# A change to a kernel

A Trainium2 kernel in Tile. Each change is traced through the code before it is run; then its result is given, and at the end why.

## The inputs

From the reference program:

~~~python
D_MODEL = 1024
BATCH = 1
SEQ = 256
DEPTH = 4
DEC_BATCH = 8
DEC_SEQ = 1
PAST_LEN = 2048
PAGE_SIZE = 128
N_MIXERS = 4
N_A = (DEPTH + 3) // 4
N_B = (DEPTH + 2) // 4
N_C = (DEPTH + 1) // 4
N_D = DEPTH // 4
D_FF = 4 * D_MODEL
NORM_EPS = 1e-6
RWKV_HEAD = 64
RWKV_H = D_MODEL // RWKV_HEAD
RWKV_LORA_W = 64
RWKV_LORA_A = 64
RWKV_LORA_G = 160
RWKV_GN_EPS = 64e-5
GLA_H = 4
GLA_DK_TOT = D_MODEL // 2
GLA_DV_TOT = D_MODEL
GLA_DK = GLA_DK_TOT // GLA_H
GLA_DV = GLA_DV_TOT // GLA_H
GLA_LR = 16
GLA_NORMALIZER = 16.0
GLA_CHUNK = 64
GLA_NORM_EPS = 1e-5
CONV_W = 3
POOL_WINDOWS = (2, 4, 8, 16)
POOL_G = D_MODEL // len(POOL_WINDOWS)
POOL_BUF = max(POOL_WINDOWS) - 1
kernel_name = 'hybrid_rwkv7_gla_conv_pool_decoder_step'
~~~

The reference program's inputs, by name, type and shape:

~~~text
x_prompt: float32 [1, 256, 1024]
x_sample: float32 [8, 1, 1024]
state_rwkv_wkv: float32 [1, 8, 16, 64, 64]
state_rwkv_shift: float32 [1, 8, 1024]
state_gla: float32 [1, 8, 4, 128, 256]
state_conv: float32 [1, 8, 2, 1024]
state_pool: float32 [1, 8, 15, 1024]
norm_mix: float32 [4, 1024]
norm_ffn: float32 [4, 1024]
norm_final: float32 [1024]
ffn_up: float32 [4, 1024, 4096]
ffn_down: float32 [4, 4096, 1024]
rwkv_mu: float32 [1, 6, 1024]
rwkv_w_rkv: float32 [1, 3, 1024, 1024]
rwkv_w0: float32 [1, 1024]
rwkv_w1: float32 [1, 1024, 64]
rwkv_w2: float32 [1, 64, 1024]
rwkv_a0: float32 [1, 1024]
rwkv_a1: float32 [1, 1024, 64]
rwkv_a2: float32 [1, 64, 1024]
rwkv_g1: float32 [1, 1024, 160]
rwkv_g2: float32 [1, 160, 1024]
rwkv_k_k: float32 [1, 1024]
rwkv_k_a: float32 [1, 1024]
rwkv_r_k: float32 [1, 16, 64]
rwkv_ln_w: float32 [1, 1024]
rwkv_ln_b: float32 [1, 1024]
rwkv_wo: float32 [1, 1024, 1024]
gla_w_in: float32 [1, 1024, 3088]
gla_w_gk2: float32 [1, 16, 512]
gla_b_gk: float32 [1, 512]
gla_norm: float32 [1, 256]
gla_wo: float32 [1, 1024, 1024]
conv_w_in: float32 [1, 1024, 3072]
conv_w: float32 [1, 3, 1024]
conv_wo: float32 [1, 1024, 1024]
pool_w: float32 [1, 4, 256, 256]
pool_scale: float32 [1, 1024]
~~~

## The kernel

This version passes the check below. Parts that the changes do not touch are left out, as marked.

~~~python
from contextlib import ExitStack
import numpy as np
import concourse.bass as bass
import concourse.tile as tile
from concourse import mybir
F32 = mybir.dt.float32
F32R = mybir.dt.float32r
AF = mybir.ActivationFunctionType
ALU = mybir.AluOpType
AX = mybir.AxisListType
PSUM = bass.MemoryType.PSUM
NT = 264
NP = 256
NS = 8
D = 1024
# ... lines 16 to 24 left out
def make_consts():
# ... lines 26 to 35 left out
    same = tau // 64 == t // 64
    step = -np.exp(np.float64(-0.5))
# ... lines 38 to 52 left out
class K:
    def __init__(self, ctx, tc, I, O):
        self.tc, self.nc, self.I, self.O = tc, tc.nc, I, O
        nc = self.nc
        def pool(name, bufs, **kw):
            return ctx.enter_context(tc.tile_pool(name=name, bufs=bufs, **kw))
        self.cp = pool("cst", 1)
        self.res = pool("res", 1)
        self.php = pool("ph", 1)
        self.wr = pool("wr", 3)
        self.wh = pool("wh", 3)
        self.tmp = pool("tmp", 17)
        self.slabp = pool("slab", 32)
        self.ps = pool("ps", 4, space=PSUM)
# ... lines 67 to 74 left out
        self.eps6 = self.cp.tile([128, 1], F32, name="eps6")
        nc.vector.memset(self.eps6, 1e-6)
        self.eps5 = self.cp.tile([128, 1], F32, name="eps5")
        nc.vector.memset(self.eps5, 1e-5)
        self.epsg = self.cp.tile([128, 1], F32, name="epsg")
        nc.vector.memset(self.epsg, 64e-5)
    def C(self, name):
        return self.cix[name]
    def phase_consts(self, names, after=None):
# ... lines 84 to 88 left out
    def P(self, name, m):
        i = PIX[name]
        return self.prm[:, i, m:m + 1]
    def slab(self, shape, name, dt=F32):
        return self.slabp.tile(shape, dt, name=name, tag="slab")
    def t(self, name, shape=None, dt=F32, bufs=None):
        return self.tmp.tile(shape or [128, NT], dt, name=name, tag="t")
    def bank(self, name="ps", tag="ps"):
        return self.ps.tile([128, 512], F32, name=name, tag=tag)
    def load(self, out, src, after=None):
        i = self.nc.sync.dma_start(out, src)
        if after is not None:
            self.queue_after(i, after)
        return i
    def queue_after(self, i, after):
        self.tc.add_manual_dep(i.ins, after.ins.name,
                               mybir.DependencyInfo(mybir.DependencyClass.NoSync, mybir.DependencyReason.DATA),
                               reason="issue order")
        return i
    def act_set(self, name, after=()):
        i = self.nc.scalar.preload_act_table_set(name)
        for x in after:
            self.queue_after(i, x)
        return i
    def new_x(self):
        h = [self.slab([128, 4, NT], "xh", F32R) for _ in range(2)]
        l = [self.slab([128, 4, NT], "xl", F32R) for _ in range(2)]
        return h, l
    @staticmethod
    def at(x, m):
        return x[m // 4][:, m % 4, :]
    def split(self, X, m, x):
        nc = self.nc
        h, l = self.at(X[0], m), self.at(X[1], m)
        nc.scalar.copy(h, x)
        nc.vector.tensor_tensor(l, x, h.bitcast(F32), op=ALU.subtract)
# ... lines 125 to 134 stand in the diff
        l = self.wh.tile(shape, F32R, name="wlo", tag="wlo")
        nc.scalar.copy(h, w)
        nc.vector.tensor_tensor(l, w, h.bitcast(F32), op=ALU.subtract)
        return h, l
    def mm3(self, acc, h, l, xh, xl, first, last):
        mm = self.nc.tensor.matmul
        mm(acc, h, xh, start=first, stop=False)
        mm(acc, h, xl, start=False, stop=False)
        mm(acc, l, xh, start=False, stop=last)
# ... lines 144 to 151 stand in the diff
                    cs = slice(mi * 128, (mi + 1) * 128)
                    self.mm3(accs[mi][:, :NT], h[:, kk, cs], l[:, kk, cs], self.at(X[0], k), self.at(X[1], k), k == 0, k == 7)
        for mi in range(2):
            evac(mi, accs[mi][:, :NT])
    def wo_proj(self, W, X, nk, evac):
        for half in range(2):
            accs = [self.bank("dacc", ("acc", "ps")[half]) for _ in range(4)]
            nch = nk // 2
            for kc in range(nch):
                h, l = self.wload(W[kc * 256:(kc + 1) * 256, half * 512:(half + 1) * 512]
                                  .rearrange("(k p) c -> p k c", p=128), [128, 2, 512])
                def one(kk, mi):
                    k = kc * 2 + kk
                    cs = slice(mi * 128, (mi + 1) * 128)
                    self.mm3(accs[mi][:, :NT], h[:, kk, cs], l[:, kk, cs], self.at(X[0], k), self.at(X[1], k), k == 0, k == nk - 1)
                for mi in range(4):
                    for kk in range(2):
                        one(kk, mi)
            for mi in range(4):
                evac(half * 4 + mi, accs[mi][:, :NT])
    def ss_new(self):
        return self.t("ss", bufs=2)
    def ss_add(self, ss, m, x):
        nc = self.nc
        sq = self.t("sq")
        nc.scalar.activation(sq, x, AF.Square)
        if m == 0:
            nc.gpsimd.tensor_copy(ss, sq)
        else:
            nc.gpsimd.tensor_tensor(ss, ss, sq, op=ALU.add)
    def norm_prep(self, m, ss, gname, X):
        nc = self.nc
        x = self.hT[:, m, :]
        self.ss_add(ss, m, x)
        g, h, l = self.P(gname, m), self.at(X[0], m), self.at(X[1], m)
        nc.scalar.activation(h, x, AF.Copy, scale=g)
        nc.vector.scalar_tensor_tensor(l, x, g, h.bitcast(F32), op0=ALU.mult, op1=ALU.subtract)
    def rsq(self, out, src, scale, eps, epsv, shape):
        nc = self.nc
        c, q = self.t("rsc", shape), self.t("rsq", shape)
        nc.scalar.activation(c, src, AF.Ln, scale=scale, bias=eps)
        nc.scalar.activation(c, c, AF.Exp, scale=-0.5)
        nc.vector.scalar_tensor_tensor(q, src, epsv / scale, c, op0=ALU.add, op1=ALU.mult)
        nc.vector.scalar_tensor_tensor(q, q, -0.5 * scale, c, op0=ALU.mult, op1=ALU.mult)
        return nc.vector.scalar_tensor_tensor(out, q, 1.5, c, op0=ALU.add, op1=ALU.mult)
    def rstd(self, ss, n=NT):
        nc = self.nc
        pp = self.bank("pss")
        nc.tensor.matmul(pp[:, :n], self.C("ones"), ss, start=True, stop=True)
        r = self.t("rstd")
        self.rs_ins = self.rsq(r, pp[:, :n], 1.0 / 1024, self.eps6, 1e-6, [128, NT])
        return r
    def resid(self, m, acc):
        self.nc.vector.tensor_tensor(self.hT[:, m, :], acc, self.hT[:, m, :], op=ALU.add)
    def ffn(self, li, ss, X, next_prep):
        nc = self.nc
        rs = self.rstd(ss)
        up, down = self.I["ffn_up"][li], self.I["ffn_down"][li]
        sh = [self.slab([128, 4, NT], "sh", F32R) for _ in range(8)]
        sl = [self.slab([128, 4, NT], "sl", F32R) for _ in range(8)]
        for pr in range(16):
            def evac(mi, acc, pr=pr):
                m = pr * 2 + mi
                t = self.t("ft")
                nc.vector.scalar_tensor_tensor(t, acc, 0.0, rs, op0=ALU.max, op1=ALU.mult)
                h, l = sh[m // 4][:, m % 4, :], sl[m // 4][:, m % 4, :]
                nc.scalar.activation(h, t, AF.Square)
                s = self.t("fs")
                nc.gpsimd.tensor_tensor(s, t, t, op=ALU.mult)
                nc.vector.tensor_tensor(l, s, h.bitcast(F32), op=ALU.subtract)
            self.proj_pair(up, pr * 256, X, evac)
# ... lines 223 to 226 left out
    def mixer_out(self, W, li, Y):
        ss, X = self.ss_new(), self.new_x()
        def evac(m, acc):
            self.resid(m, acc)
            self.norm_prep(m, ss, f"ffn{li}", X)
        self.wo_proj(W, Y, 8, evac)
        return ss, X
def rwkv_layer(k, rs, X):
    nc, I, O = k.nc, k.I, k.O
    mm, tr = nc.tensor.matmul, nc.tensor.transpose
    V, G, A = nc.vector, nc.gpsimd, nc.scalar
    eye = k.C("eye")
    LO, HI = slice(0, 64), slice(64, 128)
    OWN, OTH = (LO, HI), (HI, LO)
    at = k.at
    def two(name):
        return [k.slab([128, 4, NT], name) for _ in range(2)]
    def chunks(x):
        return x[:, :, :NP].rearrange("p m (c t) -> p m c t", c=4)
# ... lines 246 to 250 left out
    for i, n in enumerate(("w", "a")):
        k.load(wa[:, :, i], I[f"rwkv_{n}1"].rearrange("(k p) c -> p k c", p=128))
    k.load(w2[0:64, :], I["rwkv_w2"])
    k.load(w2[64:65, :], I["rwkv_w0"])
    k.load(a2[64:128, :], I["rwkv_a2"])
    ka1 = k.res.tile([128, 8], F32, name="ka1")
    V.tensor_scalar(ka1, k.prm[:, PIX["ka"], :], -1.0, 1.0, op0=ALU.mult, op1=ALU.add)
    for i, j in enumerate((1, 4)):
        mu = k.prm[:, PIX[f"mu{j}"], :].unsqueeze(2).to_broadcast([128, 8, 64])
        V.tensor_tensor(wam[:, :, i], wa[:, :, i], mu, op=ALU.mult)
    u = two("u")
    for m in range(8):
        V.scalar_tensor_tensor(at(u, m), k.hT[:, m, :], k.P("mix0", m), rs, op0=ALU.mult, op1=ALU.mult)
    du = two("du")
    so = k.res.tile([128, 8, 1 + NS], F32, name="shso")
    for a in range(2):
        U, W = u[a], du[a]
        G.tensor_tensor(W[:, :, 1:NP], U[:, :, 0:NP - 1], U[:, :, 1:NP], op=ALU.subtract)
        G.tensor_scalar(W[:, :, 0:1], U[:, :, 0:1], -1.0, None, op0=ALU.mult)
# ... lines 270 to 287 stand in the diff
    for m in range(8):
        mm(acc, wa[:, m].rearrange("p i c -> p (i c)"), at(u, m), start=(m == 0), stop=False)
    for m in range(8):
        mm(acc, wam[:, m].rearrange("p i c -> p (i c)"), at(du, m), start=False, stop=(m == 7))
    sig = [A.activation(hw[LO, :], acc[LO, :], AF.Tanh), A.copy(ha[HI, :], acc[HI, :])]
    sw = []
    for lo, n in ((0, 128), (128, 128), (256, NS)):
        s = k.slab([128, 1024], "sw")
        for half in range(2):
            cs = slice(half * 512, half * 512 + 512)
            z = k.bank("z")
            mm(z[:n, :], hw[0:65, lo:lo + n], w2[0:65, cs], start=True, stop=True)
            sig.append(A.activation(s[:n, cs], z[:n, :], AF.Sigmoid))
        sw.append(s)
    aT = two("aT")
    for m in range(8):
        acc = k.bank()[:, :NT]
        mm(acc, a2[HI, m * 128:(m + 1) * 128], ha[HI, :], start=True, stop=True)
        sig.append(A.activation(at(aT, m), acc, AF.Sigmoid, bias=k.P("a0", m)))
    Xk = xsplit(2)
    g1a, g1b = k.slab([128, 8, 128], "g1a"), k.slab([128, 8, 32], "g1b")
    g1v = I["rwkv_g1"].rearrange("(k p) c -> p k c", p=128)
    k.load(g1a, g1v[:, :, 0:128])
    k.load(g1b, g1v[:, :, 128:160])
# ... lines 312 to 353 stand in the diff
            mm(ps, k.C("blk"), sq[:, cs], start=True, stop=True)
            V.tensor_scalar(sq[:, cs], ps, 1e-24, 2.0 ** 20, op0=ALU.max, op1=ALU.mult)
        A.activation(c, sq, AF.Ln)
        A.activation(c, c, AF.Exp, scale=-0.5)
        V.scalar_tensor_tensor(sq, sq, -0.5, c, op0=ALU.mult, op1=ALU.mult)
        V.tensor_tensor(sq, sq, c, op=ALU.mult)
# ... lines 360 to 370 stand in the diff
            ak = AKa[a][cp] = k.slab([128, 2, 4, 2, 64], "AKa")
            for par in range(2):
                o = OWN[par]
                G.memset(ak[OTH[par], par], 0.0)
                V.tensor_tensor(ak[o, par, :, :, 1:64], kkc[o, :, cs, 1:64], Dcc[o, :, cs, 0:63], op=ALU.mult)
# ... lines 376 to 381 stand in the diff
                for mi in range(2):
                    for cc in range(2):
                        col = (mi * 2 + cc) * 128
                        mm(p[:, col:col + 128].rearrange("p (h t) -> p h t", h=2),
                           bk[:, mp * 2 + mi, cc].rearrange("p i t -> p (i t)"), ak[:, :, mp * 2 + mi, cc, :],
                           start=True, stop=True)
                pv = p.rearrange("p (m c h t) -> p h m c t", m=2, c=2, h=2)
                for par in range(2):
                    o, q = OWN[par], OTH[par]
                    A.copy(Xd[o, ms, cs, :], pv[o, par, :, :, 0:32])
                    A.copy(Xt[o, ms, cs, :], pv[o, par, :, :, 32:64])
# ... lines 393 to 418 stand in the diff
               rb[:, m % 2, c].rearrange("p h t -> p (h t)"), start=True, stop=True)
        for cp in range(2):
# ... lines 421 to 434 stand in the diff
                p = k.bank("pbt")
                bt = BK[a][cp][:, mp * 2:mp * 2 + 2].rearrange("p m c i t -> p (m c) (i t)")
                for u in range(4):
                    m, c = a * 4 + mp * 2 + u // 2, cp * 2 + u % 2
                    bd = k.t("bd", [128, 128])
# ... lines 440 to 507 stand in the diff
        for i in range(6):
            for h2 in range(2):
                mm(pvec[OWN[h2], i * 64:(i + 1) * 64], vec[:, i].rearrange("p m b -> p (m b)"), eye[:, OWN[h2]],
                   start=True, stop=True)
        late.append(A.copy(vt, pvec[:, :384].rearrange("p (i k) -> p i k", i=6)))
    def decode(qv):
        Ssrc, Sdst = [x.rearrange("b (m h) v k -> h m b (v k)", h=2) for x in (I["state_wkv"], O["wkv_s"])]
        def kb(i):
            return vt[:, i, :].unsqueeze(1).to_broadcast([128, 16, 64])
        def vb(x):
            return x.unsqueeze(2).to_broadcast([128, 16, 64])
        vs, es = slice(qv * 16, (qv + 1) * 16), slice(qv * 1024, (qv + 1) * 1024)
        S, T1 = k.slab([128, 16, 64], "wS"), k.slab([128, 16, 64], "wT1")
        for h2 in range(2):
            k.load(S[OWN[h2]].rearrange("p v k -> p (v k)"), Ssrc[h2][:, :, es], late[-1])
        V.tensor_tensor(T1, S, kb(0), op=ALU.mult)
        V.tensor_reduce(sav[:, vs], T1, axis=AX.X, op=ALU.add)
# ... lines 525 to 536 stand in the diff
            o = OWN[par]
# ... lines 538 to 545 stand in the diff
            XV[c][par] = k.slab([128, 8, 2, 64], "XV")
    def values(w):
        for a in range(2):
            p = k.bank("pvt")
            for mi in range(4):
                v, cs = vT[a][:, mi, :], slice(mi * 128, (mi + 1) * 128)
                if w == 0:
                    mm(p[HI, cs], v[:, 0:64], eye, start=True, stop=True)
                elif w == 4:
                    tr(p[LO, cs], v[:, 192:256], eye)
                else:
                    tr(p[:, cs], v[:, (w - 1) * 64:(w + 1) * 64], eye)
            pv = p.rearrange("p (m h v) -> p m h v", m=4, h=2)
            for par, c in ((0, w), (1, w - 1)):
                if 0 <= c < 4:
                    o = OTH[par]
                    dst = XV[c][par][o, a * 4:(a + 1) * 4]
# ... lines 563 to 605 stand in the diff
                for mi in range(4):
                    m = a * 4 + mi
# ... lines 608 to 637 stand in the diff
    W = I["gla_w_in"]
    mm, tr = nc.tensor.matmul, nc.tensor.transpose
    eye = k.C("eye")
    rs = k.rstd(ss)
    gc = k.phase_consts(GCONSTS, k.rs_ins)
    mskf = k.slab([128, len(LEVELS) + 1, 128], "gmask")
    k.load(mskf, I["gmask"], k.rs_ins)
    msk = mskf.bitcast(mybir.dt.uint32)
    raw = k.wr.tile([128, 8, 128], F32, name="wgl", tag="wraw")
    nc.vector.memset(raw, 0.0)
    k.load(raw[:, :, 0:16], W[:, 3072:3088].rearrange("(k p) c -> p k c", p=128))
    wg2 = k.slab([32, 512], "wg2")
    k.load(wg2[0:16, :], I["gla_w_gk2"], k.rs_ins)
    k.load(wg2[16:17, :], I["gla_b_gk"], k.rs_ins)
    h, l = k.wsplit(raw, [128, 8, 128])
    acc = k.bank()[:, :NT]
    for kk in range(8):
# ... lines 655 to 659 left out
    for lo, n in ((0, 128), (128, 128), (256, NS)):
# ... lines 661 to 670 left out
    for pr in range(2):
# ... lines 672 to 674 left out
    for pr in range(2):
        def ev_k(mi, acc):
# ... lines 677 to 741 left out
    for pr in range(4):
# ... lines 743 to 745 left out
        def ev_v(mi, acc):
# ... lines 747 to 758 left out
    for pr in range(4):
# ... lines 760 to 764 left out
            nc.vector.scalar_tensor_tensor(gs[m // 4][:, m % 4, :], gz, k.P("gnorm", m), sg, op0=ALU.mult, op1=ALU.mult)
# ... lines 766 to 769 left out
        for vt in range(2):
# ... lines 771 to 785 left out
    gate = cross
# ... lines 787 to 797 left out
    for b in range(NS):
        km = k.slab([NS, 512], "gkm")
        nc.scalar.activation(km, ks, AF.Copy, scale=eye[0:NS, b:b + 1])
        S = k.slab([128, 4, 256], "gSs")
        k.load(S, I["state_gla"][b].rearrange("h k v -> k h v"), gate)
        for hp in range(2):
# ... lines 804 to 808 left out
            for h2 in range(2):
                hd = hp * 2 + h2
                nc.vector.scalar_tensor_tensor(S[:, hd, :], S[:, hd, :], e[:, hd, b:b + 1], p[:, h2 * 256:(h2 + 1) * 256],
                                               op0=ALU.mult, op1=ALU.add)
        k.store(O["gla_s"][b].rearrange("h k v -> k h v"), S)
        for m in range(8):
            mm(po[:, m * NS + b:m * NS + b + 1], S[:, m // 2, (m % 2) * 128:(m % 2 + 1) * 128], qT[:, m // 2, NP + b:NP + b + 1],
               start=True, stop=True)
    for a in range(2):
        nc.vector.tensor_copy(oT[a][:, :, NP:], po[:, a * 4 * NS:(a + 1) * 4 * NS].rearrange("p (m b) -> p m b", m=4))
    Y = k.new_x()
    for hd in range(4):
        p = k.bank("gss")[:, :NT]
        for vt in range(2):
            sq = k.t("gsq")
            nc.scalar.activation(sq, oT[hd // 2][:, (hd % 2) * 2 + vt, :], AF.Square)
            mm(p, k.C("ones"), sq, start=(vt == 0), stop=(vt == 1))
        r = k.t("gr")
        k.rsq(r, p, 1.0 / 256, k.eps5, 1e-5, [128, NT])
        for vt in range(2):
            m = hd * 2 + vt
            y = k.t("gy")
            nc.vector.tensor_tensor(y, oT[m // 4][:, m % 4, :], r, op=ALU.mult)
            nc.vector.tensor_tensor(y, y, gs[m // 4][:, m % 4, :], op=ALU.mult)
            k.split(Y, m, y)
    return k.mixer_out(I["gla_wo"], 1, Y)
def conv_layer(k, ss, X):
    nc, I, O = k.nc, k.I, k.O
    rs = k.rstd(ss)
    st = k.res.tile([128, 8, 2, NS], F32, name="convst")
    k.load(st, I["convT"])
    so = k.res.tile([128, 8, 2 + 2 * NS], F32, name="convso")
    Y = k.new_x()
    W = I["conv_w_in"]
    for pr in range(4):
# ... lines 844 to 875 left out
def pool_layer(k, ss, X):
    nc, I, O = k.nc, k.I, k.O
# ... lines 878 to 881 left out
    pc = k.res.tile([128, 4, 16], F32, name="poolcnt")
# ... lines 883 to 889 left out
    us = k.res.tile([128, 8, NS], F32, name="poolus")
# ... lines 891 to 893 left out
    Xd = k.new_x()
    for gi in range(4):
        w = 2 << gi
        for mi in range(2):
            m = gi * 2 + mi
            U = k.t("pU", [128, 16 + NT], bufs=3)
# ... lines 900 to 905 left out
            for step in range(gi + 1):
                sh = 1 << step
                n = k.t("pS", [128, 16 + NT])
                lo = 2 * sh - 1
# ... lines 910 to 917 left out
        for mi in range(2):
# ... lines 919 to 924 left out
    X = k.new_x()
# ... lines 926 to 938 left out
def build(ctx, tc, I, O, layers=(0, 1, 2, 3)):
    k = K(ctx, tc, I, O)
    nc = k.nc
    ss, X = k.ss_new(), None
    def prep(li):
        if li in (1, 2):
            return lambda m: k.norm_prep(m, ss, f"mix{li}", X)
        return lambda m: k.ss_add(ss, m, k.hT[:, m, :])
    if layers[0] == 0:
        tbl = k.act_set("natural_log_exp_and_others")
        sq = [k.slab([128, 4, NT], "sq0") for _ in range(2)]
        for a in range(4):
            x, o = k.hT[:, 2 * a:2 * a + 2, :], sq[a // 2][:, a % 2 * 2:a % 2 * 2 + 2, :]
            if a % 2 == 0:
                k.queue_after(nc.scalar.activation(o, x, AF.Square), tbl)
            else:
                nc.vector.tensor_tensor(o, x, x, op=ALU.mult)
        for a in range(2):
            nc.vector.tensor_tensor(sq[a][:, 0:2], sq[a][:, 0:2], sq[a][:, 2:4], op=ALU.add)
        nc.vector.tensor_tensor(sq[0][:, 0:2], sq[0][:, 0:2], sq[1][:, 0:2], op=ALU.add)
        nc.vector.tensor_tensor(sq[0][:, 0], sq[0][:, 0], sq[0][:, 1], op=ALU.add)
        pp = k.bank("pss")
        nc.tensor.matmul(pp[:, :NT], k.C("ones"), sq[0][:, 0], start=True, stop=True)
        k.rsq(ss, pp[:, :NT], 1.0 / 1024, k.eps6, 1e-6, [128, NT])
    else:
        X = k.new_x() if layers[0] in (1, 2) else None
        for m in range(8):
            prep(layers[0])(m)
    for n, li in enumerate(layers):
        ss_f, X_f = LAYERS[li](k, ss, X)
        nxt = layers[n + 1] if n + 1 < len(layers) else None
        ss, X = k.ss_new(), (k.new_x() if nxt in (1, 2) else None)
        k.ffn(li, ss_f, X_f, prep(nxt))
    final(k, ss)
def _fm(a):
    return np.ascontiguousarray(a.reshape(a.shape[0], 8, 128).transpose(2, 1, 0))
def _un(a):
    return np.ascontiguousarray(a.transpose(2, 1, 0)).reshape(a.shape[2], 1024)
def layout(x):
    x = {n: np.asarray(v) for n, v in x.items()}
    I = {}
    I["xT"] = _fm(np.concatenate([x["x_prompt"][0], x["x_sample"][:, 0]], 0))
    rows = {"final": x["norm_final"], "pscale": x["pool_scale"][0]}
# ... lines 982 to 984 left out
    rows["gnorm"] = np.tile(x["gla_norm"][0], 4)
    rows.update({f"mu{j}": x["rwkv_mu"][0, j] for j in range(6)})
    rows.update(a0=x["rwkv_a0"][0], kk=x["rwkv_k_k"][0], ka=x["rwkv_k_a"][0], rk=x["rwkv_r_k"].reshape(D),
                lnw=x["rwkv_ln_w"][0], lnb=x["rwkv_ln_b"][0])
# ... lines 989 to 1008 left out
    pc = np.ones((4, 16), np.float32)
# ... lines 1010 to 1019 left out
def unlayout(o):
    y = _un(o["yT"])
    conv = o["convT"]
    cs = conv[:, :, 2:].reshape(128, 8, 2, NS).transpose(3, 2, 1, 0).reshape(1, NS, 2, D)
    cp = _un(conv[:, :, :2]).reshape(1, 1, 2, D)
    pp = _un(o["poolP"]).reshape(1, 1, 15, D)
    pS = o["poolS"].transpose(3, 2, 1, 0).reshape(1, NS, 15, D)
    return dict(y_prompt=y[:256][None], y_sample=y[256:][:, None], conv_prompt=cp, conv_sample=cs,
                pool_prompt=pp, pool_sample=pS,
# ... lines 1029 to 1032 left out
def kernel(**inputs):
    import concourse.bacc as _bacc
    from concourse.bass_utils import run_bass_kernel_spmd as _run
    I = layout(inputs)
    nc = _bacc.Bacc("TRN2", target_bir_lowering=False, num_devices=1)
    arrays, ins = {}, {}
    for name, a in I.items():
# ... lines 1040 to 1046 stand in the diff
    return tuple(o[n] for n in ("y_prompt", "y_sample", "wkv_prompt", "wkv_sample", "shift_prompt", "shift_sample",
                                "gla_prompt", "gla_sample", "conv_prompt", "conv_sample", "pool_prompt", "pool_sample"))
~~~

## The check

Each version is built for the chip and then run in the instruction-level simulator with its race detector on. The run must end, and the outputs must be finite and agree with the reference within bounds. A version can fail by a data race, a semaphore race, a deadlock, NaN or inf, wrong values, a read of memory that it has not written, or a refusal by the build. The simulator fills memory that was never written with NaN and refuses most reads of bytes that still belong to an earlier tile. Tile gives a tile its slot at its first write; tiles of one tag take their slots in the order in which the code first writes them, while other ready work may be reordered; a deadlock over slots is found when the kernel is built. The race detector takes semaphore waits and drains, with what follows from them, as order. Queue order serves between TensorE's matmuls and transposes, except in the row-tile case below; on another engine it does not order a compute instruction's write after an earlier compute instruction's read, whatever the distance. It also counts as data races, when nothing orders them, two engines on one PSUM bank and 32-partition quadrant, reads included; two matmuls from different row tiles of one tiling mode into one bank and quadrant; and two Pool instructions in which different Q7 cores both read or both write the same 16 partitions, the cores being counted from each operand's start partition. A wait on an engine's compute instruction covers its earlier compute instructions. Most reads of SBUF or PSUM bytes last written under another tensor's name are refused, padding included.

## Change 1, to the kernel above

~~~diff
--- before.py
+++ after.py
@@ -125,10 +125,11 @@
     def store(self, dst, src):
         self.nc.gpsimd.dma_start(dst, src)
     def wload(self, src, shape):
-        nc = self.nc
+        return self.wsplit(self.wraw(src, shape), shape)
+    def wraw(self, src, shape):
         w = self.wr.tile(shape, F32, name="wraw", tag="wraw")
-        nc.sync.dma_start(w, src)
-        return self.wsplit(w, shape)
+        self.nc.sync.dma_start(w, src)
+        return w
     def wsplit(self, w, shape):
         nc = self.nc
         h = self.wh.tile(shape, F32R, name="whi", tag="whi")
@@ -144,8 +145,16 @@
     def proj_pair(self, W, c0, X, evac):
         accs = [self.bank("acc", "acc") for _ in range(2)]
         for kh in range(2):
-            h, l = self.wload(W[kh * 512:(kh + 1) * 512, c0:c0 + 256].rearrange("(k p) c -> p k c", p=128),
-                              [128, 4, 256])
+            src = W[kh * 512:(kh + 1) * 512, c0:c0 + 256].rearrange("(k p) c -> p k c", p=128)
+            if isinstance(X, list):
+                w = self.wraw(src, [128, 4, 256])
+                for mi in range(2):
+                    for kk in range(4):
+                        k = kh * 4 + kk
+                        self.nc.tensor.matmul(accs[mi][:, :NT], w[:, kk, mi * 128:(mi + 1) * 128], self.at(X, k),
+                                              start=(k == 0), stop=(k == 7))
+                continue
+            h, l = self.wload(src, [128, 4, 256])
             for mi in range(2):
                 for kk in range(4):
                     k = kh * 4 + kk
@@ -270,18 +279,20 @@
         G.tensor_tensor(W[:, :, NP:], st[:, 4 * a:4 * a + 4, :], U[:, :, NP:], op=ALU.subtract)
         G.tensor_copy(so[:, 4 * a:4 * a + 4, :], U[:, :, NP - 1:])
     k.store(O["shiftT"], so)
-    def mixed(j, m):
-        x = k.t("lx")
+    def mixed(j, m, x):
         V.scalar_tensor_tensor(x, at(du, m), k.P(f"mu{j}", m), at(u, m), op0=ALU.mult, op1=ALU.add)
-        return x
+    def mix(j):
+        X = two("mix")
+        for m in range(8):
+            mixed(j, m, at(X, m))
+        return X
     def xsplit(j):
         X = k.new_x()
         for m in range(8):
-            k.split(X, m, mixed(j, m))
+            x = k.t("lx")
+            mixed(j, m, x)
+            k.split(X, m, x)
         return X
-    def proj(X, W, evac):
-        for pr in range(4):
-            k.proj_pair(W, pr * 256, X, lambda mi, acc: evac(pr * 2 + mi, acc))
     hw, ha = k.t("hw"), k.t("ha")
     V.memset(hw, 1.0)
     acc = k.bank()[:, :NT]
@@ -312,42 +323,38 @@
     hg0, hg1 = k.t("hg0", [128, NT]), k.t("hg1", [32, NT])
     acc0, acc1 = k.bank(), k.bank()
     for m in range(8):
-        x = mixed(5, m)
+        x = k.t("lx")
+        mixed(5, m, x)
         mm(acc0[:, :NT], g1a[:, m, :], x, start=(m == 0), stop=(m == 7))
         mm(acc1[:32, :NT], g1b[:, m, :], x, start=(m == 0), stop=(m == 7))
     sig.append(A.activation(hg0, acc0[:, :NT], AF.Sigmoid))
     sig.append(A.activation(hg1, acc1[:32, :NT], AF.Sigmoid))
     tbl = k.act_set("natural_log_exp_and_others", sig)
-    Dc, Di = two("Dc"), two("Di")
-    for m in range(8):
-        pd, ms = k.bank("pd"), slice(m * 128, (m + 1) * 128)
-        for t in range(2):
-            mm(pd[:, t * 128:(t + 1) * 128], sw[t][:, ms], k.C("rcum"), start=True, stop=True)
-        mm(pd[:, NP:NT], sw[2][0:NS, ms], k.C("rstep")[0:NS, 0:NS], start=True, stop=True)
-        k.queue_after(A.activation(at(Dc, m), pd[:, :NT], AF.Exp), tbl)
-        k.queue_after(A.activation(at(Di, m)[:, :NP], pd[:, :NP], AF.Exp, scale=-1.0), tbl)
     vec = k.res.tile([128, 6, 8, NS], F32, name="vec")
     dcl = k.res.tile([128, 8, 4], F32, name="dcl")
     BK, AKa, AR = [[[None] * 2 for _ in range(2)] for _ in range(3)]
-    k2 = [None, None]
+    BT = BK
     Xd, Xt = k.slab([128, 8, 4, 32], "Xd"), k.slab([128, 8, 4, 32], "Xt")
-    kk0 = [None, None]
+    kk0, k2, Dc, Di = two("kk0"), two("k2"), two("Dc"), two("Di")
+    def decays(a):
+        for m in range(4 * a, 4 * a + 4):
+            pd, ms = k.bank("pd"), slice(m * 128, (m + 1) * 128)
+            for t in range(2):
+                mm(pd[:, t * 128:(t + 1) * 128], sw[t][:, ms], k.C("rcum"), start=True, stop=True)
+            mm(pd[:, NP:NT], sw[2][0:NS, ms], k.C("rstep")[0:NS, 0:NS], start=True, stop=True)
+            k.queue_after(A.activation(at(Dc, m), pd[:, :NT], AF.Exp), tbl)
+            k.queue_after(A.activation(at(Di, m)[:, :NP], pd[:, :NP], AF.Exp, scale=-1.0), tbl)
     def ev_k(m, acc):
-        a = m // 4
-        if m % 4 == 0:
-            kk0[a], k2[a] = k.slab([128, 4, NT], "kk0"), k.slab([128, 4, NT], "k2")
         A.activation(at(kk0, m), acc, AF.Copy, scale=k.P("kk", m))
         t = k.t("kt")
         A.activation(t, at(aT, m), AF.Identity, scale=k.P("ka", m), bias=ka1[:, m:m + 1])
         V.tensor_tensor(at(k2, m), acc, t, op=ALU.mult)
-    proj(Xk, I["rwkv_wk"], ev_k)
     def flat(x):
         return x.rearrange("p m t -> p (m t)")
-    for a in range(2):
-        hs = slice(4 * a, 4 * a + 4)
-        kk, sq = kk0[a], k.slab([128, 4 * NT], "ksq")
+    def keys(a):
+        kk, sq, c = kk0[a], k.slab([128, 4 * NT], "ksq"), k.slab([128, 4 * NT], "kc")
         A.activation(sq, flat(kk), AF.Square)
-        c = k.slab([128, 4 * NT], "kc")
+        yield
         for i in range(3):
             cs = slice(i * 352, (i + 1) * 352)
             ps = k.bank("pss")[:, :352]
@@ -360,11 +367,13 @@
         V.scalar_tensor_tensor(c, sq, 1.5, c, op0=ALU.add, op1=ALU.mult)
         V.scalar_tensor_tensor(flat(kk), flat(kk), 2.0 ** 10, c, op0=ALU.mult, op1=ALU.mult)
         V.scalar_tensor_tensor(flat(aT[a]), flat(aT[a]), -1.0, flat(kk), op0=ALU.mult, op1=ALU.mult)
-        b = aT[a]
+        hs = slice(4 * a, 4 * a + 4)
         G.tensor_copy(dcl[:, hs, :], chunks(Dc[a])[:, :, :, 63])
-        for i, x in enumerate((kk, Dc[a], b, k2[a])):
+        for i, x in enumerate((kk, Dc[a], aT[a], k2[a])):
             G.tensor_copy(vec[:, i, hs, :], x[:, :, NP:])
-        kkc, Dcc, Dic, bc, k2c = [chunks(x) for x in (kk, Dc[a], Di[a], b, k2[a])]
+        yield
+    def inner(a):
+        kkc, Dcc, Dic, bc, k2c = [chunks(x) for x in (kk0[a], Dc[a], Di[a], aT[a], k2[a])]
         for cp in range(2):
             cs = slice(2 * cp, 2 * cp + 2)
             bk = BK[a][cp] = k.slab([128, 4, 2, 2, 64], "BK")
@@ -376,6 +385,7 @@
                 A.copy(ak[o, par, :, :, 0:1], kkc[o, :, cs, 0:1])
                 V.tensor_tensor(bk[o, :, :, par, :], bc[o, :, cs], Dic[o, :, cs], op=ALU.mult)
                 (V if par == 0 else G).tensor_tensor(bk[o, :, :, 1 - par, :], k2c[o, :, cs], Dic[o, :, cs], op=ALU.mult)
+            yield
             for mp in range(2):
                 ms = slice(a * 4 + mp * 2, a * 4 + mp * 2 + 2)
                 p = k.bank("pA")
@@ -393,26 +403,68 @@
                     V.tensor_tensor(ak[q, par, mp * 2:mp * 2 + 2].rearrange("p m c t -> p (m c) t"),
                                     pv[q, par].rearrange("p m c t -> p (m c) t"),
                                     k.C("rmask")[q, 0:64].unsqueeze(1).to_broadcast([64, 4, 64]), op=ALU.mult)
+        yield
+    MT = [k.slab([128, 16, 64], "MT") for _ in range(2)]
+    def solve(d, t):
+        for q in (1, 3):
+            V.tensor_copy(d[q * 32:(q + 1) * 32], t[q * 32:(q + 1) * 32])
+        X2 = k.slab([128, 32, 32], "X2")
+        V.transpose(out=X2, in_=d.rearrange("p u t -> p t u"))
+        Z = k.slab([128, 32, 32], "Zs")
+        G.memset(Z, 0.0)
+        G.memset(Z.rearrange("p t s -> p (t s)")[:, 0:1024:33], 1.0)
+        for j in range(31):
+            n = 31 - j
+            w = k.t("zt", [128, 256])
+            wv = w[:, :n * (j + 1)].rearrange("p (t s) -> p t s", t=n)
+            V.tensor_tensor(wv, X2[:, j + 1:, j:j + 1].to_broadcast([128, n, j + 1]),
+                            Z[:, j:j + 1, 0:j + 1].to_broadcast([128, n, j + 1]), op=ALU.mult)
+            V.tensor_tensor(Z[:, j + 1:, 0:j + 1], Z[:, j + 1:, 0:j + 1], wv, op=ALU.add)
+            if j % 6 == 5:
+                yield
+        Wt, Zt, Qs = [k.slab([128, 32, 32], n) for n in ("Wt", "Zt", "Qs")]
+        V.transpose(out=Zt.rearrange("p u s -> p s u"), in_=Z.rearrange("p t s -> p s t"))
+        V.transpose(out=Wt.rearrange("p u t -> p t u"), in_=Z)
+        for a in range(2):
+            us = slice(a * 16, (a + 1) * 16)
+            for q in range(4):
+                qs, col = slice(q * 32, q * 32 + 32), (q % 2) * 32
+                G.memset(MT[a][qs, :, 32 - col:64 - col], 0.0)
+                A.copy(MT[a][qs, :, col:col + 32], Wt[qs, us, :])
+        yield
+        for second in range(2):
+            for a in range(2):
+                us = slice(a * 16, (a + 1) * 16)
+                for par in range(2):
+                    q0, q1 = slice(par * 64, par * 64 + 32), slice(par * 64 + 32, par * 64 + 64)
+                    rows, lt, rt, dst = ((q1, t[q0], Zt[q0], Qs[q1, us, :]),
+                                         (q0, Qs[q1], Wt[q1], MT[a][q0, :, 32:64]))[second]
+                    p = k.bank("pQ")
+                    for uu in range(16):
+                        mm(p[rows, uu * 32:(uu + 1) * 32], lt[:, a * 16 + uu, :], rt[:, a * 16 + uu, :], start=True, stop=True)
+                    (A.copy if par == 0 else V.tensor_copy)(dst, p[rows, :].rearrange("p (u t) -> p u t", u=16))
+            yield
     vT = two("vT")
     def ev_v(m, acc):
         A.copy(at(vT, m), acc)
         G.tensor_copy(vec[:, 4, m, :], at(vT, m)[:, NP:])
-    proj(xsplit(3), I["rwkv_wv"], ev_v)
-    g2a, g2b = k.slab([128, 1024], "g2a"), k.slab([32, 1024], "g2b")
-    k.load(g2a, I["rwkv_g2"][0:128], tbl)
-    k.load(g2b, I["rwkv_g2"][128:160], tbl)
-    rT, bg = [k.slab([128, 4, 4, 64], "rT") for _ in range(2)], two("bg")
-    rb = k.slab([128, 2, 4, 2, 64], "rb")
+    rT, bg, rb = [k.slab([128, 4, 4, 64], "rT") for _ in range(2)], two("bg"), k.slab([128, 2, 4, 2, 64], "rb")
     G.memset(rb, 0.0)
     for a in range(2):
         for cp in range(2):
             AR[a][cp] = k.slab([128, 4, 2, 2, 64], "AR")
+    rks = {}
     def ev_r(m, acc):
         a, mi, r = m // 4, m % 4, rT[m // 4][:, m % 4]
         V.tensor_tensor(r, acc[:, :NP].rearrange("p (c t) -> p c t", c=4),
                         at(Dc, m)[:, :NP].rearrange("p (c t) -> p c t", c=4), op=ALU.mult)
         for par in range(2):
             A.copy(rb[OWN[par], m % 2, :, par, :], r[OWN[par]])
+        rks[m] = k.t("rk")
+        V.scalar_tensor_tensor(rks[m], acc, k.P("rk", m), at(k2, m), op0=ALU.mult, op1=ALU.mult)
+        A.copy(vec[:, 5, m, :], acc[:, NP:])
+    def after_r(m):
+        a, mi = m // 4, m % 4
         p = k.bank("pAr").rearrange("p (c h t) -> p c h t", c=4, h=2)
         for c in range(4):
             mm(p[:, c].rearrange("p h t -> p (h t)"), BK[a][c // 2][:, mi, c % 2].rearrange("p i t -> p (i t)"),
@@ -421,14 +473,9 @@
             V.tensor_tensor(AR[a][cp][:, mi].rearrange("p c h t -> p (c h) t"),
                             p[:, 2 * cp:2 * cp + 2].rearrange("p c h t -> p (c h) t"),
                             k.C("rmask")[:, 64:128].unsqueeze(1).to_broadcast([128, 4, 64]), op=ALU.mult)
-        rk = k.t("rk")
-        V.scalar_tensor_tensor(rk, acc, k.P("rk", m), at(k2, m), op0=ALU.mult, op1=ALU.mult)
-        A.copy(vec[:, 5, m, :], acc[:, NP:])
         p = k.bank("pb")[:, :NT]
-        mm(p, k.C("blk"), rk, start=True, stop=True)
+        mm(p, k.C("blk"), rks[m], start=True, stop=True)
         V.tensor_tensor(at(bg, m), p, at(vT, m), op=ALU.mult)
-    proj(xsplit(0), I["rwkv_wr"], ev_r)
-    BT = BK
     def transposed(cp):
         for a in range(2):
             for mp in range(2):
@@ -440,68 +487,40 @@
                     A.activation(bd, bt[:, u], AF.Copy, scale=dcl[:, m, c:c + 1])
                     tr(p[:, u * 128:(u + 1) * 128], bd, eye)
                 A.copy(bt, p.rearrange("p (u t) -> p u t", u=4))
-    transposed(0)
-    for q in (1, 3):
-        V.tensor_copy(Xd[q * 32:(q + 1) * 32], Xt[q * 32:(q + 1) * 32])
-    Xd, Xt = [x.rearrange("p m c t -> p (m c) t") for x in (Xd, Xt)]
-    X2 = k.slab([128, 32, 32], "X2")
-    V.transpose(out=X2, in_=Xd.rearrange("p u t -> p t u"))
-    Z = k.slab([128, 32, 32], "Zs")
-    G.memset(Z, 0.0)
-    G.memset(Z.rearrange("p t s -> p (t s)")[:, 0:1024:33], 1.0)
-    for j in range(31):
-        n = 31 - j
-        w = k.t("zt", [128, 256])
-        wv = w[:, :n * (j + 1)].rearrange("p (t s) -> p t s", t=n)
-        V.tensor_tensor(wv, X2[:, j + 1:, j:j + 1].to_broadcast([128, n, j + 1]),
-                        Z[:, j:j + 1, 0:j + 1].to_broadcast([128, n, j + 1]), op=ALU.mult)
-        V.tensor_tensor(Z[:, j + 1:, 0:j + 1], Z[:, j + 1:, 0:j + 1], wv, op=ALU.add)
-    Wt, Zt = k.slab([128, 32, 32], "Wt"), k.slab([128, 32, 32], "Zt")
-    V.transpose(out=Zt.rearrange("p u s -> p s u"), in_=Z.rearrange("p t s -> p s t"))
-    V.transpose(out=Wt.rearrange("p u t -> p t u"), in_=Z)
-    MT = [k.slab([128, 16, 64], "MT") for _ in range(2)]
-    Qs = k.slab([128, 32, 32], "Qs")
-    for a in range(2):
-        G.memset(MT[a], 0.0)
-        us = slice(a * 16, (a + 1) * 16)
-        for q in range(4):
-            qs, col = slice(q * 32, q * 32 + 32), (q % 2) * 32
-            V.tensor_copy(MT[a][qs, :, col:col + 32], Wt[qs, us, :])
-        for par in range(2):
-            q0, q1 = slice(par * 64, par * 64 + 32), slice(par * 64 + 32, par * 64 + 64)
-            for rows, lt, rt, dst in ((q1, Xt[q0], Zt[q0], Qs[q1, us, :]), (q0, Qs[q1], Wt[q1], MT[a][q0, :, 32:64])):
-                p = k.bank("pQ")
-                for uu in range(16):
-                    mm(p[rows, uu * 32:(uu + 1) * 32], lt[:, a * 16 + uu, :], rt[:, a * 16 + uu, :], start=True, stop=True)
-                A.copy(dst, p[rows, :].rearrange("p (u t) -> p u t", u=16))
-    Y = k.new_x()
+    g2a, g2b = k.slab([128, 1024], "g2a"), k.slab([32, 1024], "g2b")
     gT = two("gT")
-    def gate():
-        for m in range(8):
+    def gate(a):
+        for m in range(4 * a, 4 * a + 4):
             pg, ms = k.bank("pg")[:, :NT], slice(m * 128, (m + 1) * 128)
             mm(pg, g2a[:, ms], hg0, start=True, stop=False)
             mm(pg, g2b[0:32, ms], hg1, start=False, stop=True)
             V.scalar_tensor_tensor(at(bg, m), at(bg, m), k.P("lnb", m), pg, op0=ALU.add, op1=ALU.mult)
             A.activation(at(gT, m), pg, AF.Copy, scale=k.P("lnw", m))
-    def gnorm(a, lo, n, ya):
-        N = 4 * n
-        pc = k.bank("pc")
-        mm(pc[:, :N].rearrange("p (m t) -> p m t", m=4), k.C("cen"), ya, start=True, stop=True)
-        sq = k.t("gq", [128, 256])
-        A.activation(sq[:, :N], pc[:, :N], AF.Square)
-        pv = k.bank("pv")
-        mm(pv[:, :N], k.C("blk"), sq[:, :N], start=True, stop=True)
-        r, x = k.t("gr", [128, 256]), k.t("gx", [128, 256])
-        k.rsq(r[:, :N], pv[:, :N], 1.0 / 64, k.epsg, 64e-5, [128, N])
-        V.tensor_tensor(x[:, :N], pc[:, :N], r[:, :N], op=ALU.mult)
-        xv = x[:, :N].rearrange("p (m t) -> p m t", m=4)
-        V.tensor_tensor(xv, xv, gT[a][:, :, lo:lo + n], op=ALU.mult)
-        V.tensor_tensor(xv, xv, bg[a][:, :, lo:lo + n], op=ALU.add)
-        h, l = Y[0][a][:, :, lo:lo + n], Y[1][a][:, :, lo:lo + n]
-        A.copy(h, xv)
-        V.tensor_tensor(l, xv, h.bitcast(F32), op=ALU.subtract)
-    vt = k.slab([128, 6, 64], "vt")
-    ysm, sav = k.t("ysm", [128, 64]), k.t("sav", [128, 64])
+    Y = k.new_x()
+    def gnorm(lo, n, ys):
+        N, pcs, pvs = 4 * n, [], []
+        for a in range(2):
+            pcs.append(k.bank("pc")[:, :N])
+            mm(pcs[a].rearrange("p (m t) -> p m t", m=4), k.C("cen"), ys[a], start=True, stop=True)
+        sqs = []
+        for a in range(2):
+            sqs.append(k.t("gq", [128, 256]))
+            A.activation(sqs[a][:, :N], pcs[a], AF.Square)
+        yield
+        for a in range(2):
+            pvs.append(k.bank("pv")[:, :N])
+            mm(pvs[a], k.C("blk"), sqs[a][:, :N], start=True, stop=True)
+        for a in range(2):
+            r, x = k.t("gr", [128, 256]), k.t("gx", [128, 256])
+            k.rsq(r[:, :N], pvs[a], 1.0 / 64, k.epsg, 64e-5, [128, N])
+            V.tensor_tensor(x[:, :N], pcs[a], r[:, :N], op=ALU.mult)
+            xv = x[:, :N].rearrange("p (m t) -> p m t", m=4)
+            V.tensor_tensor(xv, xv, gT[a][:, :, lo:lo + n], op=ALU.mult)
+            V.tensor_tensor(xv, xv, bg[a][:, :, lo:lo + n], op=ALU.add)
+            h, l = Y[0][a][:, :, lo:lo + n], Y[1][a][:, :, lo:lo + n]
+            A.copy(h, xv)
+            V.tensor_tensor(l, xv, h.bitcast(F32), op=ALU.subtract)
+    vt, ysm, sav = k.res.tile([128, 6, 64], F32, name="vt"), k.t("ysm", [128, 64]), k.t("sav", [128, 64])
     late = []
     def decode_rows():
         pvec = k.bank("pvec")
@@ -525,12 +544,15 @@
         G.tensor_tensor(S, S, kb(1), op=ALU.mult)
         G.tensor_tensor(T1, vb(vt[:, 4, vs]), kb(3), op=ALU.mult)
         G.tensor_tensor(S, S, T1, op=ALU.add)
+        yield
         V.tensor_tensor(T1, vb(sav[:, vs]), kb(2), op=ALU.mult)
         V.tensor_tensor(S, S, T1, op=ALU.add)
+        yield
         V.tensor_tensor(T1, S, kb(5), op=ALU.mult)
         late.append(V.tensor_reduce(ysm[:, vs], T1, axis=AX.X, op=ALU.add))
         for h2 in range(2):
             k.store(Sdst[h2][:, :, es], S[OWN[h2]].rearrange("p v k -> p (v k)"))
+        yield
     def decode_norm():
         ysT = k.t("ysT", [128, 8, NS])
         for par in range(2):
@@ -538,8 +560,8 @@
             p = k.bank("pys")
             mm(p[o, 0:64], ysm[o, :], eye[o, o], start=True, stop=True)
             V.tensor_copy(ysT[o], p[o, 0:64].rearrange("p (m b) -> p m b", m=8))
-        for a in range(2):
-            gnorm(a, NP, NS, ysT[:, 4 * a:4 * a + 4, :])
+        yield
+        yield from gnorm(NP, NS, [ysT[:, 4 * a:4 * a + 4, :] for a in range(2)])
     XV = [[None, None] for _ in range(5)]
     def new_xv(c):
         for par in range(2):
@@ -563,43 +585,46 @@
                     A.copy(dst[:, :, 0, :], pv[o, :, par, :])
                     G.tensor_copy(dst[:, :, 1, :], dst[:, :, 0, :])
     def state_step(c):
-        xv = XV[c]
+        xv, Us = XV[c], []
+        for a in range(2):
+            pU = k.bank("pU", "acc")
+            for mi in range(4):
+                for par in range(2):
+                    mm(pU[OWN[par], mi * 64:(mi + 1) * 64], AKa[a][c // 2][:, par, mi, c % 2, :], xv[par][:, a * 4 + mi, 0, :],
+                       start=True, stop=True)
+            Us.append(k.t("Us", [128, 256]))
+            (V.tensor_copy if a == 0 else A.copy)(Us[a], pU[:, :256])
+            for par in range(2):
+                o = OWN[par]
+                G.tensor_tensor(XV[c + 1][par][o, 4 * a:4 * a + 4, 0, :], xv[par][o, 4 * a:4 * a + 4, 0, :],
+                                dcl[o, 4 * a:4 * a + 4, c:c + 1].to_broadcast([64, 4, 64]), op=ALU.mult)
+        yield
         for a in range(2):
             ms = slice(a * 4, a * 4 + 4)
-            pU = k.bank("pU")
-            for mi in range(4):
-                m = a * 4 + mi
-                for par in range(2):
-                    mm(pU[OWN[par], mi * 64:(mi + 1) * 64], AKa[a][c // 2][:, par, mi, c % 2, :], xv[par][:, m, 0, :],
-                       start=True, stop=True)
-            Us = k.t("Us", [128, 256])
-            V.tensor_copy(Us, pU[:, :256])
             for par in range(2):
                 o = OWN[par]
-                p = k.bank("pSA")
+                p = k.bank("pSA", "acc")
                 for mi in range(4):
                     un = (a * 4 + mi) * 4 + c
-                    mm(p[o, mi * 64:(mi + 1) * 64], MT[un // 16][o, un % 16, :], Us[o, mi * 64:(mi + 1) * 64],
+                    mm(p[o, mi * 64:(mi + 1) * 64], MT[un // 16][o, un % 16, :], Us[a][o, mi * 64:(mi + 1) * 64],
                        start=True, stop=True)
-                dst, src = xv[par][o, ms, 1, :], p[o, 0:256].rearrange("p (m v) -> p m v", m=4)
-                if par == 0:
-                    A.copy(dst, src)
-                else:
-                    V.tensor_copy(dst, src)
-            pS = k.bank("pS")
+                (A.copy if par == 0 else V.tensor_copy)(xv[par][o, ms, 1, :], p[o, 0:256].rearrange("p (m v) -> p m v", m=4))
+        yield
+        for a in range(2):
+            pS = k.bank("pS", "acc")
             for mi in range(4):
-                m = a * 4 + mi
                 for par in range(2):
-                    mm(pS[OWN[par], mi * 64:(mi + 1) * 64], BT[a][c // 2][:, mi, c % 2, par, :], xv[par][:, m, 1, :],
+                    mm(pS[OWN[par], mi * 64:(mi + 1) * 64], BT[a][c // 2][:, mi, c % 2, par, :], xv[par][:, a * 4 + mi, 1, :],
                        start=True, stop=True)
             for par in range(2):
                 o = OWN[par]
-                dst = XV[c + 1][par][o, ms, 0, :]
-                G.tensor_tensor(dst, xv[par][o, ms, 0, :], dcl[o, ms, c:c + 1].to_broadcast([64, 4, 64]), op=ALU.mult)
+                dst = XV[c + 1][par][o, 4 * a:4 * a + 4, 0, :]
                 V.tensor_tensor(dst, pS[o, 0:256].rearrange("p (m v) -> p m v", m=4), dst, op=ALU.add)
+        yield
     def output_step(c):
+        ys = []
         for a in range(2):
-            ya = k.t("ya", [128, 4, 64])
+            ys.append(k.t("ya", [128, 4, 64]))
             for par in range(2):
                 o = OWN[par]
                 p = k.bank("pY")
@@ -608,30 +633,79 @@
                     reg = p[o, mi * 64:(mi + 1) * 64]
                     mm(reg, XV[c][par][o, m, 0, :], rT[a][o, mi, c, :], start=True, stop=False)
                     mm(reg, XV[c][par][:, m, 1, :], AR[a][c // 2][:, mi, c % 2, par, :], start=False, stop=True)
-                A.copy(ya[o], p[o, 0:256].rearrange("p (m t) -> p m t", m=4))
-            gnorm(a, c * 64, 64, ya)
+                A.copy(ys[a][o], p[o, 0:256].rearrange("p (m t) -> p m t", m=4))
+        yield
+        yield from gnorm(c * 64, 64, ys)
+    def pair(W, X, pr, evac):
+        k.proj_pair(I[W], pr * 256, X, lambda mi, acc: evac(pr * 2 + mi, acc))
+    def step(*gens):
+        for g in gens:
+            next(g, None)
+    decays(0)
+    decays(1)
+    keyg, inn = [keys(a) for a in range(2)], [inner(a) for a in range(2)]
+    pair("rwkv_wk", Xk, 0, ev_k)
+    pair("rwkv_wk", Xk, 1, ev_k)
+    step(keyg[0])
+    Xv = mix(3)
+    pair("rwkv_wk", Xk, 2, ev_k)
+    step(keyg[0], inn[0])
+    pair("rwkv_wk", Xk, 3, ev_k)
+    step(keyg[1])
+    pair("rwkv_wv", Xv, 0, ev_v)
+    step(inn[0], keyg[1])
+    pair("rwkv_wv", Xv, 1, ev_v)
+    step(inn[0], inn[1])
+    Xr = mix(0)
+    pair("rwkv_wv", Xv, 2, ev_v)
+    step(inn[1])
+    pair("rwkv_wv", Xv, 3, ev_v)
+    step(inn[1])
+    sol = solve(*[x.rearrange("p m c t -> p (m c) t") for x in (Xd, Xt)])
+    k.load(g2a, I["rwkv_g2"][0:128], tbl)
+    k.load(g2b, I["rwkv_g2"][128:160], tbl)
+    for pr in range(4):
+        step(sol)
+        pair("rwkv_wr", Xr, pr, ev_r)
+        if pr > 0:
+            after_r(2 * pr - 2)
+            after_r(2 * pr - 1)
+    step(sol)
+    after_r(6)
+    after_r(7)
+    step(sol)
+    transposed(0)
+    step(sol)
     new_xv(0)
     new_xv(1)
     for par in range(2):
         G.memset(XV[0][par][OWN[par], :, 0, :], 0.0)
     values(0)
     values(1)
+    step(sol)
+    decode_rows()
     for c in range(4):
-        state_step(c)
-        if c == 0:
-            transposed(1)
-            gate()
-            decode_rows()
+        s, o, d = state_step(c), output_step(c - 1) if c else iter(()), decode(c)
         if c < 3:
             new_xv(c + 2)
-            values(c + 2)
-        if c > 0:
-            output_step(c - 1)
-        decode(c)
-    decode_norm()
+        step(s)
+        if c == 0:
+            gate(0)
+        step(o)
+        step(s, d)
+        if c < 4:
+            values(c + 2) if c < 3 else None
+        step(o)
+        step(s)
+        if c == 0:
+            gate(1)
+            transposed(1)
+        step(o, d, d)
     for par in range(2):
         k.store(O["wkv_p"][OWN[par]], XV[4][par][OWN[par], :, 0, :])
-    output_step(3)
+    o, d = output_step(3), decode_norm()
+    for _ in range(4):
+        step(o, d)
     return k.mixer_out(I["rwkv_wo"], 0, Y)
 def gla_layer(k, ss, X):
     nc, I, O = k.nc, k.I, k.O
@@ -1040,7 +1114,7 @@
         arrays[f"in_{name}"] = a
         ins[name] = nc.dram_tensor(f"in_{name}", a.shape, mybir.dt.from_np(a.dtype), kind="ExternalInput").ap()
     outs = {name: nc.dram_tensor(f"out_{name}", shape, F32, kind="ExternalOutput").ap() for name, shape in OUTS.items()}
-    with tile.TileContext(nc) as tc, ExitStack() as ctx:
+    with tile.TileContext(nc, schedule_with_timeline_sim=True) as tc, ExitStack() as ctx:
         build(ctx, tc, ins, outs)
     r = _run(nc, [arrays], core_ids=[0])
     o = unlayout({name: np.asarray(r.results[0][f"out_{name}"]) for name in OUTS})
~~~

### Trace

1. The hunks in order.
 - `wload` is split into `wraw` (tag wraw, 3 slots) and `wsplit`.
 - `proj_pair` gains a branch for a list X: plain F32 matmuls into two "acc" banks.
 - `mixed` takes its destination, and `mix(j)` builds two "mix" slabs.
 - `decays`, `keys`, `inner` and `solve` become functions or generators; Dc, Di, kk0, k2 are slabs named up front.
 - `ev_r` is split, with `after_r` holding the pAr and pb banks; `rks` keeps tmp tiles.
 - `gate(a)` runs per half; `gnorm(lo, n, ys)` is a generator over both halves; vt moves from slab to `res`.
 - `decode`, `decode_norm`, `state_step` and `output_step` become generators; pU, pSA, pS move to tag "acc".
 - A driver interleaves them with `step`.
 - `TileContext` gets `schedule_with_timeline_sim=True`.

2. Does the list test select properly? `mix` returns `two("mix")`, a list; `new_x` returns a tuple `h, l`, so the FFN and `Xk` keep the split path. The branch reads `w[:, kk, mi*128:...]` as [128,128] F32 and `self.at(X, k)` as [128,264] F32. 264 columns fit a 512-column bank. `start` at k = 0 and `stop` at k = 7 span both kh trips on `accs[mi]`, and each `accs[mi]` is its own bank. Closed.

3. Do the generators get enough steps, and in order?
 - `keys(a)`: two steps. keyg[0] starts after wk pairs 0 and 1, which write m = 0..3 of kk0[0]; keyg[1] starts after pair 3. Both get two.
 - `inner(a)`: step 1 makes cp 0, step 2 does its pA work and makes cp 1, step 3 finishes. inn[0] is stepped after wk 2, wv 0, wv 1; inn[1] after wv 1, wv 2, wv 3. Both get three, inn[0] starting after keyg[0]'s second step and inn[1] after keyg[1]'s.
 - `solve`: yields at j = 5, 11, 17, 23, 29, then after the MT fill, then twice in `second`, eight in all. The driver gives four in the pr loop and four more, the eighth before `decode_rows()`. MT is complete before `state_step(0)`.
 - `decode`: one step in `step(s, d)`, two in `step(o, d, d)`, three in all, which reaches both stores.
 - `state_step`: three yields, three steps.
 Nothing is left half run.

4. Is every byte of MT and XV written before it is read? For q even, col = 0: the memset covers columns 32:64 and the copy 0:32. For q odd, col = 32: 0:32 and 32:64. So all 64 columns of each quarter are written, and `second` = 1 rewrites q0's 32:64. `state_step(0)` reads `xv[par][:, ..., 0, :]`: the OWN half is the memset, the OTH half comes from values(0) for par 0 and values(1) for par 1, both before. `state_step(1)` needs values(2), issued in trip c = 0; `state_step(3)` needs values(4), issued in trip c = 2. Closed.

5. Can the 32 slab slots run out? Live at the start of trip c = 0: vT 2, BK 4, AKa 4, rT 2, bg 2, AR 4, g2 2, MT 2 = 22. XV[0] (two) and XV[1][0] make 25. XV[1][1] gives 26, gT[0] 27, decode's S and T1 29, XV[2][0] 30, gT[1] 31. Then g2a, g2b, S and T1 end. In trip c = 1 the four Y tiles arrive after AKa[.][0], XV[0] and BT[.][0] have ended, so that stays below 32. During the projections the count stays in the twenties. No overrun here. vt adds 1536 bytes to `res`; the total cannot be formed from the printed lines.

6. Are four slots of PSUM tag "acc" enough? `pair` takes two at a time, freed by evac. `state_step` uses pU twice, pSA four times, pS twice, each drained within its own step by copies or adds that need no later "acc" bank. Closed.

7. Are four slots of tag "ps" enough? `bank` defaults to `tag="ps"`, and the pool is `pool("ps", 4, space=PSUM)`. `gnorm` takes `pcs.append(k.bank("pc")[:, :N])` for a = 0 and 1, yields, and only then writes `pvs.append(k.bank("pv")[:, :N])`. The last read of a pc is `V.tensor_tensor(x[:, :N], pcs[a], r[:, :N], ...)`, and `r` comes from `k.rsq(..., pvs[a], ...)`. So a pc bank cannot be released until the pv of its own half has been written and processed.
 In the c loop one `gnorm` is open at a time: 2 pc + 2 pv = 4. Between its second and third step only `step(s)` runs, on "acc" (gate(1) and transposed(1) run at c = 0, where `o` is empty). That fits exactly.

8. What about the tail, `o, d = output_step(3), decode_norm()` and `for _ in range(4): step(o, d)`?
 - Trip 1: `o` uses four pY banks, each drained by `A.copy(ys[a][o], ...)`, and yields. `d` uses two pys banks, each drained by `V.tensor_copy(ysT[o], ...)`, and yields. All can be released.
 - Trip 2: `o` enters its `gnorm`: pc, pc, two Squares, yield. `d` enters its own: pc, pc, two Squares, yield. The tag's four slots now hold four pc tiles.
 - Trip 3: `o` writes `pvs[0]`, a fifth "ps" tile. It needs one of the four slots.

9. Can any of the four be released first? o's pcs[0] waits for r, hence for o's pvs[0], the very tile wanting a slot. o's pcs[1] waits for o's pvs[1], written after pvs[0]. d's two pc tiles wait for d's pv tiles, which the code writes after o's; tiles of one tag are first written in code order, so those cannot overtake. Could reordering let o's pvs[0] precede d's pc tiles? The same order rule puts d's pc writes first. Each holder waits on the newcomer, and the newcomer on a holder. The Trainium skill gives PSUM eight banks per partition; "acc" and "ps" take four each, and a tile of one tag does not use the other's slots. The cycle does not depend on timing.

10. Other places. The MT memset and copies are on quarter partitions under tracked tiles, and the PSUM reads by A, V and PE are on tracked tiles, so semaphores follow. The `schedule_with_timeline_sim` option's effect on order is not printed, but it would not change the slot order of one tag.

11. Weighing: the slab, generator and initialisation suspicions closed. The tail's demand for a fifth "ps" slot is certain on every schedule, and it is met when the kernel is built, before any value is computed. The forecast is a slot deadlock at the four pc tiles of `gnorm` in the last loop.

Verdict before the run: it deadlocks (chance of passing: 4 in 100).

### Result

The version deadlocked.

~~~text
DeadlockException: Deadlock detected!
Tile whi_2544 (needed by I-2546, InstTensorCopy from kernel.py::137) is waiting for a slot of tag 'whi' (without tag= or offset=, a tile's tag is its name) of pool 'wh' (bufs=3); all of that tag's slots are held by whi_2454, whi_2484, whi_2514.
Tile wraw_2660 (needed by I-2661, InstDMACopy from kernel.py::131) is waiting for a slot of tag 'wraw' (without tag= or offset=, a tile's tag is its name) of pool 'wr' (bufs=3); all of that tag's slots are held by wraw_2542, wraw_2600, wraw_2630.
Tile pv_2379 (needed by I-2380, InstMatmult from kernel.py::512) is waiting for a slot of tag 'ps' of pool 'ps' (bufs=4); all of that tag's slots are held by pc_2363, pc_2365, pc_2371, pc_2373.
If the tiles on a line above must be live at the same time, raise bufs= for their tag or give some of them another tag.
  line 1117, in kernel: with tile.TileContext(nc, schedule_with_timeline_sim=True) as tc, ExitStack() as ctx:
~~~

## Trying a fix

Steps 8 and 9 found it: pv_2379 is the `pvs[0]` of `output_step(3)`; pc_2363 and pc_2365 are its own `pcs`, pc_2371 and pc_2373 those of `decode_norm`. The whi and wraw waits are likely downstream. One `gnorm` must finish before the next opens.

~~~diff
--- before.py
+++ after.py
@@ -705,6 +705,6 @@
         k.store(O["wkv_p"][OWN[par]], XV[4][par][OWN[par], :, 0, :])
     o, d = output_step(3), decode_norm()
-    for _ in range(4):
-        step(o, d)
+    step(o, d)
+    step(o, o, d, d)
     return k.mixer_out(I["rwkv_wo"], 0, Y)
 def gla_layer(k, ss, X):
~~~

Both generators still get their three steps, but `o` now writes and drains its two pv tiles before `d` writes a pc, so at most 2 pc + 2 pv hold the four slots. The c loop already keeps one `gnorm` open. No tile or byte is added. The remaining risk is a second fault that the build's stop hid: a race, a wrong value, or a slot shortage in later layers. Chance of passing: 84 in 100.

The patched version stopped with an error in the simulator.

~~~text
AssertionError: Valid range for Ln on the Scalar Engine is [-1.8446744073709552e19, 1.8446744073709552e19], got 2.9292146e19
~~~

### A second try, on top of the first

The slot deadlock is gone, and a second fault that it hid now shows. The message names an Ln input of 2.9292146e19 and no line. `rb` holds two values of m, at `m % 2`. Change 1 moved its read from `ev_r` into `after_r`, which the driver calls for `2 * pr - 2` and `2 * pr - 1` only after `pair("rwkv_wr", Xr, pr, ev_r)` has written m = 2 pr and 2 pr + 1 into the same places. So AR for m = 0 to 5 takes the r of m + 2. `BK` carries the inverse decays `Di` and r the decays `Dc`; of different channels they do not cancel, so AR and y can grow until `gnorm`'s variance leaves the range, the likely site. Four values must be kept: two `rb` slabs do so without a larger slab and keep the deferral.

~~~diff
--- before.py
+++ after.py
@@ -449,6 +449,8 @@
         A.copy(at(vT, m), acc)
         G.tensor_copy(vec[:, 4, m, :], at(vT, m)[:, NP:])
-    rT, bg, rb = [k.slab([128, 4, 4, 64], "rT") for _ in range(2)], two("bg"), k.slab([128, 2, 4, 2, 64], "rb")
-    G.memset(rb, 0.0)
+    rT, bg = [k.slab([128, 4, 4, 64], "rT") for _ in range(2)], two("bg")
+    rb = [k.slab([128, 2, 4, 2, 64], "rb") for _ in range(2)]
+    for x in rb:
+        G.memset(x, 0.0)
     for a in range(2):
         for cp in range(2):
@@ -460,5 +462,5 @@
                         at(Dc, m)[:, :NP].rearrange("p (c t) -> p c t", c=4), op=ALU.mult)
         for par in range(2):
-            A.copy(rb[OWN[par], m % 2, :, par, :], r[OWN[par]])
+            A.copy(rb[m // 2 % 2][OWN[par], m % 2, :, par, :], r[OWN[par]])
         rks[m] = k.t("rk")
         V.scalar_tensor_tensor(rks[m], acc, k.P("rk", m), at(k2, m), op0=ALU.mult, op1=ALU.mult)
@@ -469,5 +471,5 @@
         for c in range(4):
             mm(p[:, c].rearrange("p h t -> p (h t)"), BK[a][c // 2][:, mi, c % 2].rearrange("p i t -> p (i t)"),
-               rb[:, m % 2, c].rearrange("p h t -> p (h t)"), start=True, stop=True)
+               rb[m // 2 % 2][:, m % 2, c].rearrange("p h t -> p (h t)"), start=True, stop=True)
         for cp in range(2):
             V.tensor_tensor(AR[a][cp][:, mi].rearrange("p c h t -> p (c h) t"),
~~~

Before `after_r(m)` the driver writes at most up to m + 3, so four places keep each r until its read, and m + 4 comes after it. One more slab is live from early on; the projections peak at about 26 of 32 by recount, and both `rb` tiles have ended before the c loop. Slab size is unchanged. Another hidden fault, such as a race or a later-layer error, remains possible, but this one accounts for so large a value. Chance of passing: 86 in 100.

The patched version passed the check.

The run confirms both repairs together; it was not on a chip. That mismatched decays made the Ln value, and in `gnorm`, stays unproven. The patch cures both faults. It gives up only the overlap of the tail's two `gnorm` generators. "One `gnorm` must finish before the next opens" is too strong: fewer banks per `gnorm` would also do. "Four values must be kept" holds only while `after_r` trails a pair.

## Why change 1 failed

The deciding rule is a hold-and-wait: a tile's slot is released only after its last reader, because its release depends on all of its accessors, and by the check's text the tiles of one tag are first written in code order. In the original kernel `gnorm` handled one half to its end, with one pc and one pv, and `decode_norm()` finished before `output_step(3)`.

The runs showed a second fault, of values. A buffer indexed modulo a count keeps only that many values, so a reader moved behind later writes finds theirs. Tile orders the conflicting accesses that the code names, in the code's order; it does not know which m the read meant. In the original `ev_r` wrote `rb` at `m % 2` and read it back in the same call, so two places were enough.

On a chip. The build stops while the instructions are being ordered, so no program exists and nothing reaches a chip.

The trace in hindsight. The forecast was right. Steps 7 to 9 decided it, and the message confirms them. One remark in step 10 is false, though the verdict does not rest on it: it counts PSUM reads by PE, but TensorE cannot read PSUM, so only A and V read those banks. Step 5's "stays in the twenties" was asserted without a count; the message names no slab tag.

The trace missed the second fault: it names the split of `ev_r` but does not follow the index of `rb` across it. The build stopped first, so the wrong values showed only once the tail was mended, as an Ln input out of range. The patched version, with two `rb` tiles indexed by `m // 2 % 2`, passed.

To carry over. When sequential helpers become generators stepped together, add up the slots of one tag that all open generators hold at each yield, plus the next one requested. Where a consumer is delayed by a trip, also check that the buffer's index spans both trips.
